# A change to a kernel

A Trainium2 kernel in Tile for eight cores. Each change is traced through the code before it is run; then its result is given, and at the end why.

## The inputs

From the reference program:

~~~python
D_MODEL = 2048
BATCH = 1
SEQ = 256
DEPTH = 1
RWKV_HEAD_DIM = 64
RWKV_HEADS = (D_MODEL // 2) // RWKV_HEAD_DIM
RWKV_DIM = RWKV_HEADS * RWKV_HEAD_DIM
DECAY_LORA = 64
ICLR_LORA = 64
GATE_LORA = 160
ATTN_HEAD_DIM = 64
ATTN_Q_HEADS = (D_MODEL // 2) // ATTN_HEAD_DIM
ATTN_KV_HEADS = max(1, ATTN_Q_HEADS // 8)
ATTN_GROUP = ATTN_Q_HEADS // ATTN_KV_HEADS
WINDOW = 128
FFN_DIM = 4 * D_MODEL
NORM_EPS = 1e-6
RWKV_GN_EPS = 64e-5
N_BRANCHES = 2
RWKV_COLS = 3 * RWKV_DIM + DECAY_LORA + ICLR_LORA + GATE_LORA
ATTN_Q_COLS = ATTN_Q_HEADS * ATTN_HEAD_DIM
ATTN_KV_COLS = ATTN_KV_HEADS * ATTN_HEAD_DIM
ATTN_COLS = ATTN_Q_COLS + 2 * ATTN_KV_COLS
GATE_COLS = N_BRANCHES * D_MODEL
IN_COLS = RWKV_COLS + ATTN_COLS + GATE_COLS
kernel_name = "hybrid_rwkv7_swa_sink_alibi_block"
_first_inputs = setup_float32
~~~

The reference program's inputs, by name, type and shape, before any split over the cores:

~~~text
x: bfloat16 [1, 256, 2048]
c: bfloat16 [1, 2048]
w_ada: bfloat16 [1, 2048, 12288]
b_ada: bfloat16 [1, 12288]
norm1_gain: bfloat16 [1, 2048]
w_in: bfloat16 [1, 2048, 8736]
b_in: bfloat16 [1, 8736]
rwkv_mix: bfloat16 [1, 3360]
rwkv_w0: bfloat16 [1, 1024]
rwkv_w2: bfloat16 [1, 64, 1024]
rwkv_a0: bfloat16 [1, 1024]
rwkv_a2: bfloat16 [1, 64, 1024]
rwkv_g2: bfloat16 [1, 160, 1024]
rwkv_k_k: bfloat16 [1, 1024]
rwkv_k_a: bfloat16 [1, 1024]
rwkv_r_k: bfloat16 [1, 16, 64]
rwkv_ln_w: bfloat16 [1, 1024]
rwkv_ln_b: bfloat16 [1, 1024]
attn_sinks: bfloat16 [1, 16]
w_branch_rwkv: bfloat16 [1, 1024, 2048]
w_branch_attn: bfloat16 [1, 1024, 2048]
w_out: bfloat16 [1, 2048, 2048]
norm2_gain: bfloat16 [1, 2048]
w_up: bfloat16 [1, 2048, 8192]
w_down: bfloat16 [1, 8192, 2048]
final_gain: bfloat16 [2048]
~~~

## The kernel

This version passes the check below. Parts that the changes do not touch are left out, as marked.

~~~python
import numpy as np
import ml_dtypes
import concourse.bass as bass
from concourse import mybir
BF = mybir.dt.bfloat16
F32 = mybir.dt.float32
ALU = mybir.AluOpType
ACT = mybir.ActivationFunctionType
AX = mybir.AxisListType
GROUPS = [list(range(8))]
ALL = ("core_a", "core_b", "hbm")
KAPPA = float(np.exp(-0.5))
NEG = -1e30
def input_shard_spec():
    col3 = (None, None, ALL)
    return {
        "rwkv_w0": (None, ALL), "rwkv_a0": (None, ALL), "rwkv_k_k": (None, ALL), "rwkv_k_a": (None, ALL),
        "rwkv_ln_w": (None, ALL), "rwkv_ln_b": (None, ALL), "rwkv_r_k": (None, ALL, None),
        "rwkv_w2": col3, "rwkv_a2": col3, "rwkv_g2": col3,
        "attn_sinks": (None, ALL),
        "w_branch_rwkv": col3, "w_branch_attn": col3, "w_out": col3, "w_up": col3,
        "w_down": (None, ALL, None),
        "norm2_gain": (None, ALL), "final_gain": (ALL,),
    }
def _tables():
    p = np.arange(128)[:, None]
    f = np.arange(128)[None, :]
    ident = (p == f)
    blk = (p // 64 == f // 64)
    strict_st = (f > p)
    incl_st = (f >= p)
    strict_ts = (f < p)
    d0 = p - f
    d1 = p + 128 - f
    b0 = np.where(d0 >= 0, -d0, NEG)
    b1a = np.where((d1 >= 0) & (d1 < 128), -d1, NEG)
    b1b = np.where(d0 >= 0, -d0, NEG)
    dup = (p % 64 == f % 64) & (p < 64)
    centre = ident - blk / 64.0
    cat = np.concatenate([ident, blk, strict_st, incl_st, strict_ts, dup, b0, b1a, b1b, centre], axis=1)
    percore = np.zeros((8, 128, 8), np.float32)
    for c in range(8):
        for q in range(36):
            j = 36 * c + q
            if j < 64:
                v = (1.0, 1.0, 0.0, 0.0)
            elif j < 128:
                v = (0.0, 0.0, 0.0, 1.0)
            else:
                v = (0.5, 0.5, 0.5, 0.0)
            percore[c, q, :4] = v
        for h in range(2):
            percore[c, :, 4 + h] = 2.0 ** (-8.0 * (2 * c + h + 1) / 16)
    return cat.astype(np.float32).astype(ml_dtypes.bfloat16), percore
def kernel(tc, ins, outs):
    nc = tc.nc
    V, S, T, G, SY = nc.vector, nc.scalar, nc.tensor, nc.gpsimd, nc.sync
    out = outs[0]
    cat_np, percore_np = _tables()
    cat_d = nc.inline_tensor(cat_np, name="tabc")
    per_d = nc.inline_tensor(percore_np, name="tabp")
    pid = SY.partition_id()
    with tc.sbuf_pool(name="co", bufs=1) as co, tc.sbuf_pool(name="wt", bufs=8) as wt, \
            tc.sbuf_pool(name="tp", bufs=2) as tp, \
            tc.psum_pool(name="mm", bufs=2) as mm, tc.psum_pool(name="rw", bufs=3) as rw, \
            tc.psum_pool(name="xa", bufs=1) as xa, tc.psum_pool(name="tr", bufs=2) as tr:
        def big(n, shape=(128, 256), dt=F32, tag=None):
            return co.tile(list(shape), dt, name=n, tag=tag or n)
        modS = big("modS", (128, 4))
        modG = big("modG", (128, 8, 4))
        loS = big("loS", (36, 256), BF)
        loG = big("loG", (36, 8, 256), BF)
        yaG = big("yaG", (128, 8, 256), BF)
        yrG = [big(f"yrG{h}", (128, 8, 128), BF) for h in range(2)]
        meG = [big(f"meG{h}", (128, 8, 256), BF) for h in range(2)]
        xG = [big(f"xG{h}", (128, 8, 262), BF) for h in range(2)]
        rsG = [[meG[h][:, 2 * g:2 * g + 2, :].rearrange("p r f -> p (r f)").rearrange("p (r f) -> p r f", r=8)
                for g in range(4)] for h in range(2)]
        fiG = [[big(f"fiG{h}{g}", (128, 8, 64), BF) for g in range(4)] for h in range(2)]
        sqG = [big(f"sqG{h}", (128, 8, 2), BF) for h in range(2)]
        shared = [modG, loG, yaG] + yrG + meG + xG + fiG[0] + fiG[1] + sqG
        paced = []
        SYNC = mybir.DependencyInfo(mybir.DependencyClass.Sync, mybir.DependencyReason.DATA)
        def load(dst, src, after=None, depth=0, eng=SY):
            i = eng.dma_start(out=dst, in_=src)
            i = getattr(i, "ins", i)
            if after is not None:
                tc.add_manual_dep(i, getattr(after, "ins", after).name, SYNC, reason="keep the DMA rings free for an exchange")
            if depth:
                if len(paced) >= depth:
                    tc.add_manual_dep(i, paced[-depth].name, SYNC, reason="bounded DMA queue")
                paced.append(i)
            return i
        def row(ap):
            return ap.rearrange("(o d) -> o d", o=1)
        def load_half(t, src, depth=3, after=None):
            for q in range(2):
                load(t[:, q * 8:(q + 1) * 8, :], src[:, q * 8:(q + 1) * 8, :], after if q == 0 else None, depth)
        def wtile(shape=(128, 16, 256)):
            return wt.tile(list(shape), BF, name="w")
        wadaT = ins["w_ada"][0].rearrange("(p k) (s d) -> p k s d", k=16, s=6)
        def load_ada(s, depth=3, after=None):
            t = wtile()
            load_half(t, wadaT[:, :, s, bass.ds(pid * 256, 256)], depth, after)
            return t
        with tc.manual_schedule():
            zer = big("zer", (128, 384), BF)
            V.memset(zer[:], 0.0)
            mhalf = big("mhalf", (128, 4))
            V.memset(mhalf[:], -0.5)
            one1 = big("one1", (128, 1), BF)
            V.memset(one1[:], 1.0)
            onesf = big("onesf", (128, 128))
            V.memset(onesf[:], 1.0)
            LW = big("LW", (36, 10, 128), BF)
            V.memset(LW[:], 0.0)
            wlh = big("wlh", (128, 16, 100), BF)
            V.memset(wlh[:, :, 36:64], 0.0)
            cum = big("cum", (128, 2, 129))
            V.memset(cum[:, :, 0:1], 0.0)
            xS = [big(f"xS{a}", (128, 262), BF) for a in range(2)]
            for a in range(2):
                for m in range(2):
                    V.memset(xS[a][:, m * 130 + 129:m * 130 + 130], 0.0)
            x_t = big("x_t", (128, 2, 2048), BF)
            load(x_t[:, 0], ins["x"][0, 0:128, :])
            idt = big("idt", (128, 256), BF)
            load(idt[:], cat_d[:, 0:256], eng=S)
            ident = idt[:, 0:128]
            blk = idt[:, 128:256]
            c_t = big("c_t", (128, 16), BF)
            load(c_t[:], ins["c"][0].rearrange("(p k) -> p k", k=16), eng=S)
            VQ = big("VQ", (6, 128), BF)
            VP = big("VP", (7, 128), BF)
            for i, n in enumerate(["rwkv_w0", "rwkv_a0", "rwkv_k_k", "rwkv_k_a", "rwkv_ln_w", "rwkv_ln_b"]):
                load(VP[i:i + 1, :], ins[n][:, :], eng=G)
            load(VP[6:7, :], ins["rwkv_r_k"].rearrange("o h d -> o (h d)"), eng=G)
            w2, a2, g2 = ins["rwkv_w2"][0], ins["rwkv_a2"][0], ins["rwkv_g2"][0]
            load(LW[0:36, 0, :], w2[0:36, :], eng=G)
            load(LW[0:28, 1, :], w2[36:64, :], eng=G)
            load(LW[28:36, 2, :], a2[0:8, :], eng=G)
            load(LW[0:36, 3, :], a2[8:44, :], eng=G)
            load(LW[0:20, 4, :], a2[44:64, :], eng=G)
            load(LW[20:36, 5, :], g2[0:16, :], eng=G)
            load(LW[0:36, 6:10, :], g2[16:160, :].rearrange("(r p) f -> p r f", p=36), eng=G)
            ada = {}
            ada[1] = load_ada(1, 0)
            VR = big("VR", (28, 128), BF)
            load(VR[0:16, :], ins["norm1_gain"][0].rearrange("(k p) -> k p", p=128))
            bada = ins["b_ada"][0].rearrange("(s d) -> s d", s=6)
            for m in range(2):
                load(VR[16 + 6 * m:22 + 6 * m, :], bada[:, bass.ds(pid * 256 + m * 128, 128)])
            ada[0] = load_ada(0, 0)
            junk = wtile((128, 2, 2048))
            winT = ins["w_in"][0].rearrange("(k p) f -> p k f", p=128)
            w_lo = big("w_lo", (128, 16, 36), BF)
            load(w_lo[:], winT[:, :, bass.ds(pid * 36 + 3072, 36)])
            load(x_t[:, 1], ins["x"][0, 128:256, :])
            VL = big("VL", (2, 36), BF)
            b_in = ins["b_in"][0]
            mix = ins["rwkv_mix"][0]
            load(VL[0:1, :], row(b_in[bass.ds(pid * 36 + 3072, 36)]))
            load(VL[1:2, :], row(mix[bass.ds(pid * 36 + 3072, 36)]))
            per = big("per", (128, 8))
            load(per[:], per_d[bass.ds(pid, 1)].rearrange("o p f -> (o p) f"))
            load(VQ[0:3, :], b_in[0:3072].rearrange("(j d) -> j d", j=3)[:, bass.ds(pid * 128, 128)])
            load(VQ[3:6, :], mix[0:3072].rearrange("(j d) -> j d", j=3)[:, bass.ds(pid * 128, 128)])
            with tc.collective(replica_groups=GROUPS, shared_outs=[t[:] for t in shared], sems=20) as cc:
                sems = list(cc.sems)
                def gather(dst, src):
                    s = sems.pop(0)
                    inc = cc.remote_dma_broadcast_einops(dst[:], src, remote_sem=s, repeat="R p f -> S p R f")
                    cc.wait_inc(s, inc, acquire=[dst[:]])
                    gate_of.append(G.memset(gate[:], 0.0))
                    return gate_of[-1]
                gate_of = []
                gate = big("gate", (1, 1))
                xT = big("hT", (128, 2, 16, 128), BF)
                rsb1 = big("rsb1")
                identf = big("identf", (128, 128))
                ssq1 = [tp.tile([128, 1], F32, name="ssq") for _ in range(2)]
                def x_transpose(a, q, on_act):
                    pt = mm.tile([128, 8, 128], BF, name="mm")
                    for k in range(8):
                        T.transpose(pt[:, k, :], x_t[:, a, (q * 8 + k) * 128:(q * 8 + k + 1) * 128], ident)
                    dst = xT[:, a, q * 8:(q + 1) * 8, :]
                    if on_act is None:
                        return pt
                    if on_act:
                        S.copy(dst, pt[:])
                    else:
                        V.tensor_copy(dst, pt[:])
                def x_ssq(a):
                    S.activation(junk[:, a], x_t[:, a], ACT.Square, accum_out=ssq1[a][:])
                def x_pow(a):
                    V.tensor_scalar(ssq1[a][:], ssq1[a][:], 1.0 / 2048, 1e-6, ALU.mult, ALU.add)
                    G.tensor_tensor(ssq1[a][:], ssq1[a][:], mhalf[:, 0:1], ALU.pow)
                def x_rsb(a):
                    rb = tp.tile([128, 128], F32, name="rb", tag="gsq")
                    V.tensor_scalar(rb[:], identf[:], 0.0, ssq1[a][:], ALU.mult, ALU.add)
                    prb = tr.tile([128, 128], F32, name="tr")
                    T.matmul(prb[:], rb[:], identf[:], start=True, stop=True)
                    S.copy(rsb1[:, a * 128:(a + 1) * 128], prb[:])
                XX = xa.tile([128, 512], F32, name="X")
                X = XX[:, 0:384]
                def warm(n):
                    for _ in range(n):
                        T.matmul(X, zer[:, 0:128], zer[:, 0:384], start=True, stop=True, skip_group_check=True)
                def keep(n):
                    for _ in range(n):
                        T.matmul(XX[:, 384:512], zer[:, 0:128], zer[:, 0:128], start=True, stop=True, skip_group_check=True)
                warm(8)
                ct = big("ct", (128, 16))
                cact = big("cact", (128, 16, 2), BF)
                S.activation(ct[:], c_t[:], ACT.Tanh, scale=0.5)
                V.tensor_scalar(ct[:], ct[:], 0.5, 0.5, ALU.mult, ALU.add)
                V.tensor_tensor(ct[:], c_t[:], ct[:], ALU.mult)
                V.tensor_copy(cact[:, :, 0], ct[:])
                V.tensor_tensor(cact[:, :, 1], ct[:], cact[:, :, 0], ALU.subtract)
                V.tensor_copy(identf[:], ident)
                x_transpose(0, 0, False)
# ... lines 222 to 225 left out
                VRT = big("VRT", (128, 28))
                def ada_cols(s, dst):
                    ps = tr.tile([128, 2, 2], F32, name="tr")
                    for m in range(2):
                        for k in range(16):
                            T.matmul(ps[:, m, :], ada[s][:, k, m * 128:(m + 1) * 128], cact[:, k, :], start=k == 0, stop=k == 15)
                    V.tensor_tensor(dst, ps[:, :, 0], VRT[:, 16 + s:28:6], ALU.add)
                    return V.tensor_tensor(dst, ps[:, :, 1], dst, ALU.add)
                ps1 = rw.tile([128, 2, 2], F32, name="rw")
# ... lines 235 to 237 left out
                pvr = tr.tile([128, 28], BF, name="tr")
# ... lines 239 to 242 left out
                ps0 = [rw.tile([128, 2], F32, name="rw") for _ in range(2)]
# ... lines 244 to 262 left out
                VB = big("VB", (8, 128), BF)
# ... lines 264 to 283 left out
                wlf = co.tile([128, 16, 36], F32, name="wlf", tag="x1")
                shh = big("shh", (128, 8, 2, 2), BF)
                G.tensor_copy(shh[:, :, :, 0], modG[:, :, 0:2])
                G.tensor_tensor(shh[:, :, :, 1], modG[:, :, 0:2], shh[:, :, :, 0], ALU.subtract)
                V.tensor_tensor(wlf[:, 0:8], w_lo[:, 0:8], sgk[:, 0:8].unsqueeze(2).to_broadcast([128, 8, 36]), ALU.mult)
                G.tensor_tensor(wlf[:, 8:16], w_lo[:, 8:16], sgk[:, 8:16].unsqueeze(2).to_broadcast([128, 8, 36]), ALU.mult)
                for k0 in (0, 8):
                    ks = slice(k0, k0 + 8)
                    V.tensor_copy(wlh[:, ks, 0:36], wlf[:, ks])
                    V.tensor_tensor(wlh[:, ks, 64:100], wlf[:, ks], wlh[:, ks, 0:36], ALU.subtract)
                    if k0 == 0:
                        x_pow(1)
# ... lines 296 to 300 left out
                def scale_x(lo, hi):
                    for k in range(lo, hi):
                        V.tensor_scalar(xs[:, k, 0:256].rearrange("p (a t) -> p a t", a=2), xT[:, :, k, :], sgn[:, k // 2, k % 2:k % 2 + 1], None, ALU.mult)
                def scale_act(*ks):
                    for k in ks:
                        S.activation(xs[:, k, 0:256].rearrange("p (a t) -> p a t", a=2), xT[:, :, k, :], ACT.Copy, scale=sgn[:, k // 2, k % 2:k % 2 + 1])
                warm(1)
                plc = tr.tile([36, 2], F32, name="tr")
                for k in range(16):
                    T.matmul(plc[:], w_lo[:, k, :], shh[:, k // 2, k % 2, :], start=k == 0, stop=k == 15)
                pvl = tr.tile([36, 2], BF, name="tr")
                T.transpose(pvl[:], VL[:], ident[0:2, 0:2])
                plo = rw.tile([100, 256], F32, name="rw")
                for a in range(2):
                    ko = list(range(16)) if a == 0 else list(range(8, 16)) + list(range(8))
                    for k in ko:
                        T.matmul(plo[:, a * 128:(a + 1) * 128], wlh[:, k, :], xT[:, a, k, :], start=k == ko[0], stop=k == ko[-1])
                for k in (13, 14, 15):
                    G.tensor_scalar(xs[:, k, 0:256].rearrange("p (a t) -> p a t", a=2), xT[:, :, k, :], sgn[:, k // 2, k % 2:k % 2 + 1], None, ALU.mult)
                prb = tr.tile([128, 128], F32, name="tr")
                rb = tp.tile([128, 128], F32, name="rb", tag="gsq")
# ... lines 322 to 329 left out
                pvq = tr.tile([128, 13], BF, name="tr")
# ... lines 331 to 334 left out
                lo_l = co.tile([36, 256], F32, name="lo_l", tag="th")
                S.copy(lo_l[:], plo[64:100, :])
                S.copy(rsb1[:, 128:256], prb[:])
                lo_s = co.tile([36, 256], F32, name="lo_s", tag="kkn")
# ... lines 339 to 341 left out
                def proj(w, order=range(16)):
                    ps = mm.tile([128, 257], F32, name="mm")
                    order = list(order)
                    for k in order:
                        T.matmul(ps[:], w[:, k, :], xs[:, k, 0:257], start=k == order[0], stop=k == order[-1])
                    return ps
                def proj_steps(w, box, lo=0, step=4, x=xs):
                    ps = mm.tile([128, 257], F32, name="mm")
                    for k in range(16):
                        T.matmul(ps[:], w[:, k, lo:lo + 128], x[:, k, 0:257], start=k == 0, stop=k == 15)
                        if k == 15:
                            box.append(ps)
                        if k % step == step - 1:
                            yield
                def normed(ps, bias):
                    c = tp.tile([128, 1], F32, name="pc", bufs=4)
                    V.tensor_tensor(c[:], ps[:, 256:257], bias, ALU.add)
                    t = tp.tile([128, 256], F32, name="shT", bufs=2)
                    V.tensor_tensor(t[:], ps[:, 0:256], rsb1[:], ALU.mult)
                    return t, c
                def shift_a(ps, n, c, om, dve=None):
                    P = tp.tile([n, 257], F32, name="shP", bufs=2)
                    V.tensor_tensor(P[:, 1:257], ps[:, 0:256], rsb1[0:n, :], ALU.mult)
                    V.tensor_scalar(P[:, 0:1], c, -1.0, None, ALU.mult)
                    t = tp.tile([n, 256], F32, name="shT", bufs=2)
                    if dve:
                        dve.tensor_scalar(t[:], P[:, 1:257], om, c, ALU.mult, ALU.add)
                    else:
                        S.activation(t[:], P[:, 1:257], ACT.Identity, scale=om, bias=c)
                    return P, t
                def shift_b(Pt, mixv, dst):
                    P, t = Pt
                    V.scalar_tensor_tensor(dst, P[:, 0:256], mixv, t[:], ALU.mult, ALU.add)
                lo_f = co.tile([36, 256], F32, name="lo_f", tag="sw")
                scale_act(9, 8, 7)
                Plo = tp.tile([36, 257], F32, name="shP", bufs=2)
                V.tensor_tensor(Plo[:, 1:257], lo_s[:], rsb1[0:36, :], ALU.mult)
                V.tensor_scalar(Plo[:, 0:1], clo[:], -1.0, None, ALU.mult)
                tlo = tp.tile([36, 256], F32, name="shT", bufs=2)
# ... lines 381 to 384 left out
                KK, RK, LNW, LNB = vq[:, 8:9], vq[:, 12:13], vq[:, 10:11], vq[:, 11:12]
# ... lines 386 to 388 left out
                lo_t = co.tile([36, 256], F32, name="lo_t", tag="th")
                S.activation(lo_t[:], lo_f[:], ACT.Tanh, scale=per[0:36, 0:1])
                lo_b = co.tile([36, 256], F32, name="lo_b", tag="kkn")
                V.tensor_scalar(lo_b[:], lo_f[:], per[0:36, 3:4], per[0:36, 2:3], ALU.mult, ALU.add)
# ... lines 393 to 424 left out
                def rkv_a(ps, j, dve=None):
                    c = tp.tile([128, 1], F32, name="pc", bufs=4)
                    V.tensor_tensor(c[:], ps[:, 256:257], vq[:, j:j + 1], ALU.add)
                    return shift_a(ps, 128, c[:], omm[:, j:j + 1], dve)
                def rkv_b(Pt, j):
                    t = big(f"rkv{j}", dt=BF)
                    shift_b(Pt, vq[:, 3 + j:4 + j], t[:])
                    return t
# ... lines 433 to 436 left out
                ksq = big("ksq", dt=BF)
                S.activation(ksq[:], kT[:], ACT.Square, scale=KK)
                pz = rw.tile([128, 256], F32, name="rw")
                for i, r in enumerate((0, 1)):
                    T.matmul(pz[:], LW[:, i, :], loG[:, r, :], start=i == 0, stop=i == 1)
                pa = rw.tile([128, 256], F32, name="rw")
                for i, r in enumerate((1, 2, 3)):
                    T.matmul(pa[:], LW[:, 2 + i, :], loG[:, r, :], start=i == 0, stop=i == 2)
                pss = rw.tile([128, 2, 2], F32, name="rw")
# ... lines 446 to 448 left out
                sw = big("sw")
                S.activation(sw[:], pz[:], ACT.Tanh, scale=0.5, bias=hv[:, 0:1])
                rn = big("rn", (128, 2, 2))
                V.tensor_scalar(rn[:], pss[:], 1e-24, None, ALU.max)
                G.tensor_tensor(rn[:].rearrange("p a h -> p (a h)"), rn[:].rearrange("p a h -> p (a h)"), mhalf[:], ALU.pow)
                vT = rkv_b(Ptv, 2)
                th = big("th")
                S.activation(th[:], pa[:], ACT.Tanh, scale=0.5, bias=hv[:, 1:2])
                pq_ = mm.tile([128, 257], F32, name="mm")
                def proj_q(ks):
                    for k in ks:
                        T.matmul(pq_[:], w_q[:, k, :], xs[:, k, 0:257], start=k == 0, stop=k == 15)
                proj_q(range(0, 4))
                pvt = mm.tile([128, 2, 128], F32, name="mm")
# ... lines 463 to 468 left out
                for h in range(2):
                    t = tp.tile([128, 384], F32, name="abias")
                    G.tensor_scalar(t[:], ndist, per[:, 4 + h:5 + h], None, ALU.mult)
                    abias.append(t)
                def attention():
# ... lines 474 to 479 left out
                    pkd = tr.tile([128, 256], F32, name="tr")
# ... lines 481 to 483 left out
                    pva = tr.tile([128, 2, 128], BF, name="tr")
# ... lines 485 to 495 left out
                    def scores(h):
                        p0 = 64 * h
                        ps = tr.tile([128, 384], F32, name="tr")
                        T.matmul(ps[:, 0:128], qT[p0:p0 + 64, 0:128], kd[p0:p0 + 64, 0:128], start=True, stop=True)
                        T.matmul(ps[:, 128:384], qT[p0:p0 + 64, 128:256], kd[p0:p0 + 64, 0:256], start=True, stop=True)
                        return ps
                    def biased(h, ps):
                        s = tp.tile([128, 384], F32, name="as")
                        V.scalar_tensor_tensor(s[:], ps[:], 0.125, abias[h][:], ALU.mult, ALU.add)
                        return s
                    def maxima(h, s):
                        V.tensor_reduce(mx[:, h, 0:1], s[:, 0:128], AX.X, ALU.max)
                        V.tensor_reduce(mx[:, h, 1:2], s[:, 128:384], AX.X, ALU.max)
                        V.tensor_scalar(mx[:, h], mx[:, h], sinkf[:, h:h + 1], -1.0, ALU.max, ALU.mult)
                        V.tensor_scalar(sd[:, h], mx[:, h], sinkf[:, h:h + 1], None, ALU.add)
                    def expo_a(h, s):
                        S.activation(sd[:, h], sd[:, h], ACT.Exp)
                        Pm = tp.tile([128, 384], BF, name="aP")
                        S.activation(Pm[:, 0:128], s[:, 0:128], ACT.Exp, bias=mx[:, h, 0:1], accum_out=den[:, h, 0:1])
                        return Pm
                    def expo_b(h, s, Pm):
                        S.activation(Pm[:, 128:384], s[:, 128:384], ACT.Exp, bias=mx[:, h, 1:2], accum_out=den[:, h, 1:2])
                    def turned(Pm):
                        pPT = tr.tile([128, 3, 128], BF, name="tr")
                        for j in range(3):
                            T.transpose(pPT[:, j, :], Pm[:, j * 128:(j + 1) * 128], ident)
                        PT = tp.tile([128, 3, 128], BF, name="aPT")
                        V.tensor_copy(PT[:], pPT[:])
                        return PT
                    def values(h, PT):
                        psO = tr.tile([128, 2, 64], F32, name="tr")
                        T.matmul(psO[:, 0, :], PT[:, 0, :], va[:, 0, :], start=True, stop=True)
                        T.matmul(psO[:, 1, :], PT[:, 1, :], va[:, 0, :], start=True, stop=False)
                        T.matmul(psO[:, 1, :], PT[:, 2, :], va[:, 1, :], start=False, stop=True)
                        V.tensor_tensor(den[:, h], den[:, h], sd[:, h], ALU.add)
                        V.reciprocal(den[:, h], den[:, h])
                        V.tensor_tensor(Oa[:, :, h], psO[:], den[:, h].unsqueeze(2).to_broadcast([128, 2, 64]), ALU.mult)
# ... lines 533 to 548 left out
                    PT = turned(Pm)
# ... lines 550 to 555 left out
                    PT = turned(Pm)
# ... lines 557 to 559 left out
                    pOT = tr.tile([128, 2, 128], BF, name="tr")
# ... lines 561 to 567 left out
                def gates(j):
                    for m in range(2):
                        box = []
                        yield from proj_steps(w_g[j], box, m * 128, 2, xn)
                        p = box.pop()
                        c = tp.tile([128, 1], F32, name="pc", bufs=4)
                        V.tensor_scalar(c[:], p[:, 256:257], vq[:, 15 + 2 * j + m:16 + 2 * j + m], 0.5, ALU.add, ALU.mult)
                        t = big(f"gth{j}{m}")
                        S.activation(t[:], p[:, 0:256], ACT.Tanh, scale=0.5, bias=c[:])
                        gth[j][m] = t
                rbox = []
                def fillers():
                    yield from proj_steps(w_rkv[0], rbox, 0, 2)
                    yield from gates(0)
                    yield from gates(1)
                fill = fillers()
                att = attention()
                def f(n=0, m=0):
                    for _ in range(m):
                        next(att, None)
                    for _ in range(n):
                        next(fill, None)
# ... lines 590 to 594 left out
                prn = rw.tile([128, 2, 128], F32, name="rw")
                for a in range(2):
                    rnb = tp.tile([128, 128], F32, name="rnb", tag="gsq")
                    V.tensor_copy(rnb[:].rearrange("p (h j) -> p h j", h=2), rn[:, a].unsqueeze(2).to_broadcast([128, 2, 64]))
                    T.matmul(prn[:, a, :], rnb[:], identf[:], start=True, stop=True)
                pg = rw.tile([128, 256], F32, name="rw")
                for i, r in enumerate((3, 4, 5, 6, 7)):
                    T.matmul(pg[:], LW[:, 5 + i, :], loG[:, r, :], start=i == 0, stop=i == 4)
                proj_q(range(6, 9))
# ... lines 604 to 608 left out
                for a in range(2):
                    S.activation(E1[:, a], cum[:, a], ACT.Exp, scale=-KAPPA / 2, bias=bp[:, a:a + 1])
                for a in range(2):
                    S.activation(E2[:, a], cum[:, a, 1:129], ACT.Exp, scale=KAPPA / 2, bias=bp[:, 2 + a:3 + a])
                kkn = big("kkn")
                V.scalar_tensor_tensor(kkn[:], kT[:], KK, prn[:].rearrange("p a t -> p (a t)"), ALU.mult, ALU.mult)
# ... lines 615 to 624 left out
                ssc = big("ssc", (128, 1))
                S.activation(ssc[:], cum[:, 1, 64:65], ACT.Exp, scale=-KAPPA / 2)
                def halves(ap):
                    return ap.rearrange("p (a t) -> p a t", a=2)
                AR = big("AR", (128, 2, 2, 128), BF)
                BT = big("BT", (128, 2, 128), BF)
                KT = big("KT", (128, 2, 128), BF)
# ... lines 632 to 634 left out
                PB, QB, KB = [None, None], [None, None], [None, None]
                def m_st(h, L, which, pool=rw, nm="rw"):
                    p0 = 64 * h
                    ps = pool.tile([128, 2, 128], F32, name=nm)
                    for a in range(2):
                        T.matmul(ps[0:64, a], L[p0:p0 + 64, a, 0:64], AR[p0:p0 + 64, a, which], start=True, stop=True)
                        T.matmul(ps[64:128, a, 64:128], L[p0:p0 + 64, a, 64:128], AR[p0:p0 + 64, a, which, 64:128], start=True, stop=True)
                        T.matmul(ps[64:128, a, 0:64], L[p0:p0 + 64, a, 64:128], zer[p0:p0 + 64, 0:64], start=True, stop=True)
                    return ps
                def m_ev(ps, o, which):
                    V.tensor_tensor(o[:, :, which * 128:(which + 1) * 128], ps[:],
                                    mask2[:, which * 128:(which + 1) * 128].unsqueeze(1).to_broadcast([128, 2, 128]), ALU.mult)
                def m_ts(h, pool=rw, nm="rw"):
                    p0 = 64 * h
                    ps = pool.tile([128, 2, 128], F32, name=nm)
                    for a in range(2):
                        T.matmul(ps[64:128, a, :], AR[p0:p0 + 64, a, 0, 64:128], BT[p0:p0 + 64, a, :], start=True, stop=True)
                        T.matmul(ps[0:64, a, 0:64], AR[p0:p0 + 64, a, 0, 0:64], BT[p0:p0 + 64, a, 0:64], start=True, stop=True)
                        T.matmul(ps[0:64, a, 64:128], AR[p0:p0 + 64, a, 0, 0:64], zer[p0:p0 + 64, 0:64], start=True, stop=True)
                    return ps
                def m_tsev(ps, o):
                    V.tensor_tensor(o[:], ps[:], mts.unsqueeze(1).to_broadcast([128, 2, 128]), ALU.mult)
# ... lines 657 to 662 left out
                pvb = tr.tile([128, 8], BF, name="tr")
# ... lines 664 to 676 left out
                def xcopy():
                    Xb = tp.tile([128, 384], BF, name="Xb")
                    S.copy(Xb[:], X)
                    return Xb
                def apply(Q, Xb):
                    for h in range(2):
                        T.matmul(X[:, h * 64:h * 64 + 64], Q[h][0], Xb[:, h * 64:h * 64 + 64], start=False, stop=True, skip_group_check=True)
                        T.matmul(X[:, 128:384].rearrange("p (a c) -> p a c", a=2)[:, :, h * 64:h * 64 + 64], Q[h][1],
                                 Xb[:, 128:384].rearrange("p (a c) -> p a c", a=2)[:, :, h * 64:h * 64 + 64],
                                 start=False, stop=True, skip_group_check=True)
                Qo = None
                for st in range(6):
                    pq = rw.tile([128, 4, 128], F32, name="rw")
# ... lines 690 to 692 left out
                    if st < 5:
                        pp = rw.tile([128, 4, 128], F32, name="rw")
# ... lines 695 to 710 left out
                    qn = tp.tile([128, 4, 128], BF, name="qn", bufs=3)
                    V.tensor_copy(qn[:], pq[:])
                    if st < 5:
                        pn = tp.tile([128, 4, 128], BF, name="pn")
# ... lines 715 to 720 left out
                    if st == 1:
# ... lines 722 to 724 left out
                        pbk = tr.tile([128, 2, 128], BF, name="tr")
                        T.transpose(pbk[:, 0, :], BT[:, 0, :], ident)
                        T.transpose(pbk[:, 1, :], KT[:, 0, :], ident)
                        BK = big("BK", (128, 2, 128), BF)
# ... lines 729 to 761 left out
                pbn = rw.tile([128, 256], F32, name="rw")
# ... lines 763 to 769 left out
                psS = rw.tile([128, 128], F32, name="rw")
                T.matmul(psS[:], BK[:, 1, :], Vc[:, 0, :], start=True, stop=False)
                T.matmul(psS[:], BK[:, 0, :], Xf[:, 0:128], start=False, stop=True)
                pwt = tr.tile([128, 128], BF, name="tr")
                T.transpose(pwt[:], Xf[:, 256:384], ident)
                WT = big("WT", (128, 128), BF)
# ... lines 776 to 780 left out
                psY0 = rw.tile([128, 128], F32, name="rw")
                for h in range(2):
                    c0 = slice(h * 64, h * 64 + 64)
                    T.matmul(psY0[:, c0], KB[h][:, 0, 128:256], Vc[:, 0, c0], start=True, stop=False)
                    T.matmul(psY0[:, c0], QB[h][:, 0, 128:256], Xf[:, c0], start=False, stop=True)
                def gn_sq(psY):
                    sq = tp.tile([128, 128], F32, name="gsq")
                    S.activation(sq[:], psY[:], ACT.Square)
                    return sq
                def gn_a(sq):
                    ss = tp.tile([128, 2], F32, name="gss")
                    V.tensor_reduce(ss[:], sq[:].rearrange("p (h i) -> p h i", h=2), AX.X, ALU.add)
                    V.tensor_scalar(ss[:], ss[:], 1.0 / 64, 64e-5, ALU.mult, ALU.add)
                    G.tensor_tensor(ss[:], ss[:], mhalf[:, 0:2], ALU.pow)
                    return ss
                def gn_b(psY, ss):
                    yn = tp.tile([128, 128], BF, name="gyn")
                    V.tensor_tensor(yn[:].rearrange("p (h i) -> p h i", h=2), psY[:].rearrange("p (h i) -> p h i", h=2),
                                    ss[:].unsqueeze(2).to_broadcast([128, 2, 64]), ALU.mult)
                    pyT = rw.tile([128, 128], BF, name="rw")
                    T.transpose(pyT[:], yn[:], ident)
                    return pyT
                def gn_c(a, pyT):
                    t = tp.tile([128, 128], F32, name="gt")
                    V.scalar_tensor_tensor(t[:], pyT[:], LNW, bvl[:, a * 128:(a + 1) * 128], ALU.mult, ALU.add)
                    yS = big(f"yrS{a}", (128, 128), BF)
                    V.scalar_tensor_tensor(yS[:], t[:], LNB, gT[:, a * 128:(a + 1) * 128], ALU.add, ALU.mult)
                    return gather(yrG[a], yS[:])
# ... lines 809 to 814 left out
                psY1 = rw.tile([128, 128], F32, name="rw")
                T.matmul(psY1[:], AR[:, 1, 1, :], Sb[:], start=True, stop=False, skip_group_check=True)
                for h in range(2):
                    c0 = slice(h * 64, h * 64 + 64)
                    T.matmul(psY1[:, c0], KB[h][:, 1, 128:256], Vc[:, 1, c0], start=False, stop=False, skip_group_check=True)
                ss0 = gn_a(sq0)
                f(0, 1)
                f(2)
                for h in range(2):
                    c0 = slice(h * 64, h * 64 + 64)
                    T.matmul(psY1[:, c0], QB[h][:, 1, 128:256], U1[:, c0], start=False, stop=h == 1, skip_group_check=True)
                sq1 = gn_sq(psY1)
                f(0, 1)
# ... lines 828 to 844 left out
                def load_uh(j, q, after=None):
                    if q == 0:
                        w_u.append(wtile())
                    load(w_u[j][:, q * 8:(q + 1) * 8, :], uw[:, q * 8:(q + 1) * 8, j * 256:(j + 1) * 256], after, 3)
# ... lines 849 to 854 left out
                pxo = tr.tile([128, 2, 2, 128], BF, name="tr")
# ... lines 856 to 861 left out
                for a in range(2):
                    for m in range(2):
                        ps = mm.tile([128, 128], F32, name="mm")
                        for k in range(8):
                            T.matmul(ps[:], w_br[0][:, k, m * 128:(m + 1) * 128], yrG[a][:, k, :], start=k == 0, stop=k == 7)
                        t = tp.tile([128, 128], F32, name="mg0", bufs=4)
                        V.scalar_tensor_tensor(t[:], gth[0][m][:, a * 128:(a + 1) * 128], 1.0, ps[:], ALU.add, ALU.mult)
                        mr.append(t)
                for a in range(2):
                    meS = big(f"meS{a}", (128, 2, 128), BF)
                    for m in range(2):
                        ps = mm.tile([128, 128], F32, name="mm")
# ... lines 874 to 877 left out
                        V.tensor_tensor(meS[:, m, :], t, mr[2 * a + m][:], ALU.add)
                    go = gather(meG[a], meS[:].rearrange("p m t -> p (m t)"))
                load_uh(0, 1, go)
                load_uh(1, 0)
# ... lines 882 to 891 left out
                sq2 = [tp.tile([128, 2, 128], BF, name="sq2") for _ in range(2)]
                def wo_mm(a, m):
                    ps = mm.tile([128, 128], F32, name="mm")
                    for k in range(16):
                        T.matmul(ps[:], w_o[:, k, m * 128:(m + 1) * 128], meG[a][:, k // 2, (k % 2) * 128:(k % 2) * 128 + 128],
                                 start=k == 0, stop=k == 15)
                    return ps
                def wo_ev(a, m, ps):
                    V.scalar_tensor_tensor(x1[:, a, m], ps[:], gt1[:, m:m + 1], xoT[:, m, a, :], ALU.mult, ALU.add)
                    S.activation(sq2[a][:, m], x1[:, a, m], ACT.Square)
                    V.tensor_scalar(xS[a][:, m * 130:m * 130 + 128], x1[:, a, m], g2s[:, m:m + 1], None, ALU.mult)
                def wo_end(a):
                    pq = tr.tile([128, 1], F32, name="tr")
                    for m in range(2):
                        T.matmul(pq[:], sq2[a][:, m], one1[:], start=m == 0, stop=m == 1)
                    V.tensor_copy(xS[a][:, 260:261], pq[:])
                    V.tensor_tensor(xS[a][:, 261:262], pq[:], xS[a][:, 260:261], ALU.subtract)
                    return gather(xG[a], xS[a][:])
                wo_ev(0, 0, wo_mm(0, 0))
                wo_ev(0, 1, wo_mm(0, 1))
                po = wo_mm(1, 0)
                wo_end(0)
                wo_ev(1, 0, po)
                wo_ev(1, 1, wo_mm(1, 1))
                warm(2)
                go = wo_end(1)
                load_uh(1, 1, go)
                for j in (2, 3):
                    for q in range(2):
                        load_uh(j, q)
                w_d = []
                for j in range(4):
                    t = wtile((128, 2, 2048))
                    for q in range(2):
                        load(t[:, q, :], ins["w_down"][0].rearrange("(k p) f -> p k f", p=128)[:, 2 * j + q, :], None, 3)
                    w_d.append(t)
                ada[5] = load_ada(5)
                load(fgb[:], ins["final_gain"][:].partition_broadcast(128))
                xt = big("xt", (128, 2, 256), tag="wlh")
                act = co.tile([128, 8, 256], BF, name="act", tag="hT")
                s2 = big("s2", (128, 8))
                rsb2 = [None, None]
                def up_norm_a(a):
                    ssq = tp.tile([128, 1], F32, name="ssq")
                    V.tensor_reduce(ssq[:], xG[a][:, :, 260:262], AX.XY, ALU.add)
                    V.tensor_scalar(ssq[:], ssq[:], 1.0 / 2048, 1e-6, ALU.mult, ALU.add)
                    G.tensor_tensor(ssq[:], ssq[:], mhalf[:, 0:1], ALU.pow)
                    rb = tp.tile([128, 128], F32, name="rb", tag="gsq")
                    V.tensor_scalar(rb[:], identf[:], 0.0, ssq[:], ALU.mult, ALU.add)
                    return rb
                def up_norm_b(a, rb):
                    prb = tr.tile([128, 128], F32, name="tr")
                    T.matmul(prb[:], rb[:], identf[:], start=True, stop=True)
                    rsb = tp.tile([128, 128], F32, name="rsb", tag="gt")
                    S.copy(rsb[:], prb[:])
                    rsb2[a] = rsb
                def up_mm(a, f, pool=mm, nm="mm"):
                    n = 129 if a == 0 else 128
                    ps = pool.tile([128, 129], F32, name=nm)
                    for k in range(16):
                        T.matmul(ps[:, 0:n], w_u[f // 2][:, k, (f % 2) * 128:(f % 2) * 128 + 128],
                                 xG[a][:, k // 2, (k % 2) * 130:(k % 2) * 130 + n], start=k == 0, stop=k == 15)
                    return ps
                def up_ev(a, f, ps):
                    if a == 0:
                        V.tensor_copy(s2[:, f:f + 1], ps[:, 128:129])
                    t = tp.tile([128, 128], F32, name="upt", bufs=2)
                    V.tensor_tensor(t[:], ps[:, 0:128], rsb2[a][:], ALU.mult)
                    S.activation(t[:], t[:], ACT.Relu, bias=s2[:, f:f + 1])
                    S.activation(act[:, f, a * 128:(a + 1) * 128], t[:], ACT.Square)
                rb = up_norm_a(0)
                u = [up_mm(0, 0), up_mm(0, 1)]
                up_norm_b(0, rb)
                up_ev(0, 0, u[0])
                rb = up_norm_a(1)
                up_ev(0, 1, u[1])
                u = [up_mm(1, 0, rw, "rw"), up_mm(1, 1, rw, "rw")]
                up_norm_b(1, rb)
                up_ev(1, 0, u[0])
                up_ev(1, 1, u[1])
                pxt = rw.tile([128, 2, 2, 128], F32, name="rw")
                for a in range(2):
                    for m in range(2):
                        T.transpose(pxt[:, a, m, :], x1[:, a, m], identf[:])
                S.copy(xt[:], pxt[:].rearrange("p a m c -> p a (m c)"))
                for f0 in range(2, 8, 2):
                    for a in range(2):
                        for f in (f0, f0 + 1):
                            up_ev(a, f, up_mm(a, f))
                gt2 = big("gt2", tag="kkn")
                def second_gate():
                    g5 = big("g5", (128, 2))
                    ada_cols(5, g5[:])
                    pg2 = rw.tile([128, 2, 128], F32, name="rw")
                    for m in range(2):
                        dg = tp.tile([128, 128], F32, name="dg", tag="gsq")
                        V.tensor_scalar(dg[:], identf[:], g5[:, m:m + 1], None, ALU.mult)
                        T.matmul(pg2[:, m, :], onesf[:], dg[:], start=True, stop=True)
                    S.copy(gt2[:], pg2[:].rearrange("p m c -> p (m c)"))
                ov = out[0].rearrange("(a p) f -> p a f", p=128)
                ot2 = co.tile([128, 2, 8, 256], BF, name="ot2", tag="x_t")
                x3 = [big(f"x3{a}", tag=("km", "bn")[a]) for a in range(2)]
                fisem = [sems.pop(0), sems.pop(0)]
                finc = [0, 0]
                def down_acc(a, gs, pools):
                    ps = [p.tile([128, 512], F32, name=n) for p, n in pools]
                    for f in range(8):
                        for i, g in enumerate(gs):
                            T.matmul(ps[i][:], act[:, f, a * 128:(a + 1) * 128],
                                     w_d[f // 2][:, f % 2, :].rearrange("p (s g c) -> p s g c", s=8, g=4)[:, :, g, :], start=f == 0, stop=f == 7)
                    return ps
                def down_out(a, g, ps):
                    pS = tp.tile([128, 512], BF, name="rsS", bufs=4)
                    S.copy(pS[:], ps[:])
                    s = sems.pop(0)
                    inc = cc.remote_dma_broadcast_einops(rsG[a][g], pS[:], remote_sem=s, rearrange="R p (S f) -> S p R f")
                    cc.wait_inc(s, inc, acquire=[rsG[a][g]])
                def down_mm(a, g):
                    down_out(a, g, down_acc(a, (g,), [(mm, "mm")])[0])
                ssg = big("ssg", (128, 2, 4))
                def red(a, g):
                    sm = tp.tile([128, 64], F32, name="sm")
                    V.tensor_reduce(sm[:], rsG[a][g].rearrange("p r f -> p f r"), AX.X, ALU.add)
                    c0 = slice(g * 64, g * 64 + 64)
                    V.tensor_tensor(sm[:], sm[:], gt2[:, c0], ALU.mult)
                    V.tensor_tensor(x3[a][:, c0], sm[:], xt[:, a, c0], ALU.add)
                    sq3 = tp.tile([128, 64], F32, name="sq3")
                    S.activation(sq3[:], x3[a][:, c0], ACT.Square, accum_out=ssg[:, a, g:g + 1])
                    fS = tp.tile([128, 64], BF, name="fS", bufs=4)
                    V.tensor_tensor(fS[:], x3[a][:, c0], fgb[:, c0], ALU.mult)
                    finc[a] += cc.remote_dma_broadcast_einops(fiG[a][g][:], fS[:], remote_sem=fisem[a], repeat="R p f -> S p R f")
                def red_end(a):
                    ss3 = tp.tile([128, 1], F32, name="ss3")
                    V.tensor_reduce(ss3[:], ssg[:, a], AX.X, ALU.add)
                    sqS = tp.tile([128, 2], BF, name="sqS")
                    V.tensor_copy(sqS[:, 0:1], ss3[:])
                    V.tensor_tensor(sqS[:, 1:2], ss3[:], sqS[:, 0:1], ALU.subtract)
                    finc[a] += cc.remote_dma_broadcast_einops(sqG[a][:], sqS[:], remote_sem=fisem[a], repeat="R p f -> S p R f")
                    cc.wait_inc(fisem[a], finc[a], acquire=[t[:] for t in fiG[a]] + [sqG[a][:]])
                def final_a(a):
                    ssq = tp.tile([128, 1], F32, name="ssq")
                    V.tensor_reduce(ssq[:], sqG[a][:], AX.XY, ALU.add)
                    V.tensor_scalar(ssq[:], ssq[:], 1.0 / 2048, 1e-6, ALU.mult, ALU.add)
                    G.tensor_tensor(ssq[:], ssq[:], mhalf[:, 0:1], ALU.pow)
                    return ssq
                def final_b(a, ssq):
                    ot = ot2[:, a]
                    for g in range(4):
                        o = ot[:, :, g * 64:g * 64 + 64]
                        if g == 3:
                            S.activation(o, fiG[a][g][:], ACT.Copy, scale=ssq[:])
                        else:
                            V.tensor_scalar(o, fiG[a][g][:], ssq[:], None, ALU.mult)
                    SY.dma_start(out=ov[:, a, :], in_=ot.rearrange("p r f -> p (r f)"))
                ps = down_acc(0, (0, 1, 2), [(mm, "mm"), (mm, "mm"), (rw, "rw")])
                for g in range(3):
                    down_out(0, g, ps[g])
                down_mm(0, 3)
                second_gate()
                red(0, 0)
                down_mm(1, 0)
                red(0, 1)
                red(0, 2)
                red(0, 3)
                red_end(0)
                down_mm(1, 1)
                red(1, 0)
                ssq = final_a(0)
                down_mm(1, 2)
                final_b(0, ssq)
                red(1, 1)
                down_mm(1, 3)
                red(1, 2)
                red(1, 3)
                red_end(1)
                ssq = final_a(1)
                final_b(1, ssq)
~~~

## The check

Each version is built for the chip and then run in the instruction-level simulator with its race detector on. The run must end, and the outputs must be finite and agree with the reference within bounds. A version can fail by a data race, a semaphore race, a deadlock, NaN or inf, wrong values, a read of memory that it has not written, or a refusal by the build. The simulator fills memory that was never written with NaN and refuses most reads of bytes that still belong to an earlier tile. Tile gives a tile its slot at its first write; tiles of one tag take their slots in the order in which the code first writes them, while other ready work may be reordered; a deadlock over slots is found when the kernel is built.

## Change 1, to the kernel above

~~~diff
--- before.py
+++ after.py
@@ -76,8 +76,9 @@
         xG = [big(f"xG{h}", (128, 8, 262), BF) for h in range(2)]
         rsG = [[meG[h][:, 2 * g:2 * g + 2, :].rearrange("p r f -> p (r f)").rearrange("p (r f) -> p r f", r=8)
                 for g in range(4)] for h in range(2)]
-        fiG = [[big(f"fiG{h}{g}", (128, 8, 64), BF) for g in range(4)] for h in range(2)]
-        sqG = [big(f"sqG{h}", (128, 8, 2), BF) for h in range(2)]
+        PIECES = (((0, 2), (2, 2)), ((0, 2), (2, 1), (3, 1)))
+        fiG = [[big(f"fiG{h}{g}", (128, 8, 64 * n), BF) for g, n in PIECES[h]] for h in range(2)]
+        sqG = [big(f"sqG{h}", (128, 8, 1)) for h in range(2)]
         shared = [modG, loG, yaG] + yrG + meG + xG + fiG[0] + fiG[1] + sqG
         paced = []
         SYNC = mybir.DependencyInfo(mybir.DependencyClass.Sync, mybir.DependencyReason.DATA)
@@ -1008,61 +1009,64 @@
                     cc.wait_inc(s, inc, acquire=[rsG[a][g]])
                 def down_mm(a, g):
                     down_out(a, g, down_acc(a, (g,), [(mm, "mm")])[0])
-                ssg = big("ssg", (128, 2, 4))
-                def red(a, g):
-                    sm = tp.tile([128, 64], F32, name="sm")
-                    V.tensor_reduce(sm[:], rsG[a][g].rearrange("p r f -> p f r"), AX.X, ALU.add)
-                    c0 = slice(g * 64, g * 64 + 64)
+                def red_a(a, i):
+                    g, n = PIECES[a][i]
+                    sm = tp.tile([128, 64 * n], F32, name="sm", tag="mg0", bufs=4)
+                    src = meG[a][:, 2 * g:2 * g + 2 * n, :].rearrange("p r f -> p (r f)").rearrange("p (g r f) -> p g f r", g=n, r=8)
+                    V.tensor_reduce(sm[:].rearrange("p (g f) -> p g f", g=n), src, AX.X, ALU.add)
+                    return sm
+                def red_b(a, i, sm):
+                    g, n = PIECES[a][i]
+                    c0 = slice(g * 64, (g + n) * 64)
                     V.tensor_tensor(sm[:], sm[:], gt2[:, c0], ALU.mult)
                     V.tensor_tensor(x3[a][:, c0], sm[:], xt[:, a, c0], ALU.add)
-                    sq3 = tp.tile([128, 64], F32, name="sq3")
-                    S.activation(sq3[:], x3[a][:, c0], ACT.Square, accum_out=ssg[:, a, g:g + 1])
-                    fS = tp.tile([128, 64], BF, name="fS", bufs=4)
+                    fS = tp.tile([128, 64 * n], BF, name="fS", tag="sq2", bufs=2)
                     V.tensor_tensor(fS[:], x3[a][:, c0], fgb[:, c0], ALU.mult)
-                    finc[a] += cc.remote_dma_broadcast_einops(fiG[a][g][:], fS[:], remote_sem=fisem[a], repeat="R p f -> S p R f")
+                    finc[a] += cc.remote_dma_broadcast_einops(fiG[a][i][:], fS[:], remote_sem=fisem[a], repeat="R p f -> S p R f")
                 def red_end(a):
-                    ss3 = tp.tile([128, 1], F32, name="ss3")
-                    V.tensor_reduce(ss3[:], ssg[:, a], AX.X, ALU.add)
-                    sqS = tp.tile([128, 2], BF, name="sqS")
-                    V.tensor_copy(sqS[:, 0:1], ss3[:])
-                    V.tensor_tensor(sqS[:, 1:2], ss3[:], sqS[:, 0:1], ALU.subtract)
+                    sq3 = tp.tile([128, 256], F32, name="sq3", tag="shT")
+                    sqS = tp.tile([128, 1], F32, name="sqS")
+                    S.activation(sq3[:], x3[a][:], ACT.Square, scale=float(2048 ** -0.5), accum_out=sqS[:])
                     finc[a] += cc.remote_dma_broadcast_einops(sqG[a][:], sqS[:], remote_sem=fisem[a], repeat="R p f -> S p R f")
                     cc.wait_inc(fisem[a], finc[a], acquire=[t[:] for t in fiG[a]] + [sqG[a][:]])
                 def final_a(a):
                     ssq = tp.tile([128, 1], F32, name="ssq")
                     V.tensor_reduce(ssq[:], sqG[a][:], AX.XY, ALU.add)
-                    V.tensor_scalar(ssq[:], ssq[:], 1.0 / 2048, 1e-6, ALU.mult, ALU.add)
-                    G.tensor_tensor(ssq[:], ssq[:], mhalf[:, 0:1], ALU.pow)
+                    G.scalar_tensor_tensor(ssq[:], ssq[:], 1e-6, mhalf[:, 0:1], ALU.add, ALU.pow)
                     return ssq
                 def final_b(a, ssq):
                     ot = ot2[:, a]
-                    for g in range(4):
-                        o = ot[:, :, g * 64:g * 64 + 64]
-                        if g == 3:
-                            S.activation(o, fiG[a][g][:], ACT.Copy, scale=ssq[:])
-                        else:
-                            V.tensor_scalar(o, fiG[a][g][:], ssq[:], None, ALU.mult)
-                    SY.dma_start(out=ov[:, a, :], in_=ot.rearrange("p r f -> p (r f)"))
+                    for r in (slice(0, 4), slice(4, 8)):
+                        for i, (g, n) in enumerate(PIECES[a]):
+                            o = ot[:, r, g * 64:(g + n) * 64]
+                            if g + n == 4:
+                                S.activation(o, fiG[a][i][:, r], ACT.Copy, scale=ssq[:])
+                            else:
+                                V.tensor_scalar(o, fiG[a][i][:, r], ssq[:], None, ALU.mult)
+                        if a == 1:
+                            SY.dma_start(out=ov[:, a, r.start * 256:r.stop * 256], in_=ot[:, r].rearrange("p r f -> p (r f)"))
+                    if a == 0:
+                        SY.dma_start(out=ov[:, a, :], in_=ot.rearrange("p r f -> p (r f)"))
                 ps = down_acc(0, (0, 1, 2), [(mm, "mm"), (mm, "mm"), (rw, "rw")])
                 for g in range(3):
                     down_out(0, g, ps[g])
-                down_mm(0, 3)
+                down_out(0, 3, down_acc(0, (3,), [(rw, "rw")])[0])
                 second_gate()
-                red(0, 0)
+                sm0 = red_a(0, 0)
                 down_mm(1, 0)
-                red(0, 1)
-                red(0, 2)
-                red(0, 3)
+                sm1 = red_a(0, 1)
+                red_b(0, 0, sm0)
+                red_b(0, 1, sm1)
+                down_mm(1, 1)
                 red_end(0)
-                down_mm(1, 1)
-                red(1, 0)
+                down_mm(1, 2)
+                sm0 = red_a(1, 0)
+                red_b(1, 0, sm0)
                 ssq = final_a(0)
-                down_mm(1, 2)
+                down_mm(1, 3)
                 final_b(0, ssq)
-                red(1, 1)
-                down_mm(1, 3)
-                red(1, 2)
-                red(1, 3)
+                red_b(1, 1, red_a(1, 1))
+                red_b(1, 2, red_a(1, 2))
                 red_end(1)
                 ssq = final_a(1)
                 final_b(1, ssq)
~~~

### Trace

1. The hunks, in order.
 - Hunk 1: `PIECES` is added. `fiG` becomes two tiles for h=0, (128,8,128) each, and three for h=1, (128,8,128), (128,8,64) and (128,8,64). `sqG` becomes F32 (128,8,1). `shared` is shorter.
 - Hunk 2, `red`: split into `red_a` (sum over ranks, tile `sm` under tag `mg0`, bufs 4) and `red_b` (gate, residual, `fS` under tag `sq2`, bufs 2, send). `ssg` and the per-piece squares go.
 - Hunk 2, `red_end`: one `ACT.Square` over `x3[a]` with scale 2048^-0.5, junk output `sq3` under tag `shT`, accumulator into F32 `sqS`.
 - Hunk 2, `final_a`: `G.scalar_tensor_tensor` with add and pow. `final_b`: two rank halves, and for a=1 two output DMAs.
 - Hunk 2, the sequence: `down_out(0, 3, ...)` uses an `rw` bank; reductions and down products are interleaved anew.

2. `fiG` and `sqG` sizes. For h=0, 2 × 8·128·2 = 4096 bytes; before, 4 × 1024 = 4096. For h=1, 2048+1024+1024 = 4096. `sqG` is 8·4 = 32 bytes against 8·2·2 = 32. Nothing grows, and `ssg` and the tags `sm`, `sq3` and `fS` vanish. Names run over `fiG00`, `fiG02`, `fiG10`, `fiG12`, `fiG13`, so no two tiles share a tag.

3. `red_a` indexing. `down_out` sends into `rsG[a][g]`, which is `meG[a][:, 2g:2g+2, :]` flattened to 512 elements and read as r=8, f=64. `red_a` takes `meG[a][:, 2 * g:2 * g + 2 * n, :]`, 512n elements, as `(g r f)` with g=n, r=8, hence f=64.
 - Piece (0,2): element 512·g + 64·r + f, the same place as `rsG[a][0]` and `rsG[a][1]`.
 - Piece (2,1), rows 4:6: 512 elements, g of size 1.
 - Piece (3,1), rows 6:8.
 The reduction runs over r, the last axis, and gives (128, n, 64), matching `sm[:].rearrange("p (g f) -> p g f", g=n)`. The operand has three free dims. BF input sums into an F32 output.

4. Are all bytes that `red_a` reads already awaited? Each `down_out` issues `cc.wait_inc(s, inc, acquire=[rsG[a][g]])` on its own semaphore. Before `red_a(0, 0)` and `red_a(0, 1)`: g=0..3 of a=0 are all sent and awaited. Before `red_a(1, 0)`: `down_mm(1, 0)`, `(1, 1)` and `(1, 2)`; it needs g=0,1. Before `red_a(1, 1)`: g=2 came from `down_mm(1, 2)`. Before `red_a(1, 2)`: g=3 came from `down_mm(1, 3)`. A remote write to rows 4:6 of `meG[1]` may be in flight while rows 0:4 are read; the byte ranges are disjoint. The alias between the `rsG` view and `meG` is one tensor, so the dependence is by bytes of that tensor.

5. Does the arrival in `meG` still follow its old readers? Remote cores send `rsG` only after they consumed `xG`, and this core sends `xS[a]` after the `wo_mm` products that read `meG[a]`. The order there is not altered.

6. Pool slots of `mg0`. Four `mr` tiles, then five `sm`. The `mr` tiles are last read in the `meS` sums, long before. `sm` four deep: the fifth, `red_a(1, 2)`, reuses that of `red_a(0, 0)`, read by `red_b(0, 0)` earlier. At most two are live. Size is 512 bytes or less, equal to the tag's old tile.

7. `sq2` slots. The old tiles are (128,2,128) BF, 512 bytes; `fS` needs at most 256. Both `sq2` are read by the matmuls of `wo_end`, finished earlier in order. Then fS(0,0), fS(0,1), fS(1,0), fS(1,1), fS(1,2). The third and fourth reuse slots of sends made before `red_end(0)`'s wait. The fifth reuses fS(1,0)'s slot, before `red_end(1)` waits on `fisem[1]`.
 Can the multiply into fS(1,2) overwrite a source still being sent? The send takes `fS[:]` as a traced operand, so the slot's release depends on that accessor. The wait in `red_end` counts arrivals, not outgoing reads, so it was not what protected the source. Nor is a cycle shown: the send of fS(1,0) needs no later instruction of this core. How the send reports local completion is not printed, so a residual doubt stays.

8. `shT` for `sq3`: (128,256) F32, the same shape as the projection tiles of that tag, pool depth 2 as before. Old `shT` tiles are all consumed in the mixing phase. Only two `sq3` are made.

9. Semaphore values of `fisem`. For a=0 there are 2 piece sends and 1 sum send; for a=1, 3 and 1. `finc[a]` adds each returned `inc`, and the only wait, after the last send, takes the full total. No wait sits at a partial value. `fisem` are still two pops, and `down_out` still pops eight, so the twenty semaphores are not exceeded by the change. The acquire list covers all tiles of `fiG[a]` and `sqG[a]`.

10. Arithmetic. `Square(x · 2048^-0.5)` summed over 256 columns gives a core's share divided by 2048. All 256 columns of `x3[a]` are written: 0:128 and 128:256 for a=0; 0:128, 128:192 and 192:256 for a=1. `final_a` sums eight shares into the mean, adds 1e-6 and raises to `mhalf` = -0.5. F32 replaces the high/low BF pair, so precision is not lost. The accumulator output goes to `sqS`, allocated F32; the Trainium skill, on activation tables, says it adds the fp32 results along the free dim.

11. `G.scalar_tensor_tensor(ssq, ssq, 1e-6, mhalf[:, 0:1], add, pow)`. All operands are SBUF, F32, [128,1]; no PSUM reaches GpSimd. The in-place pow on G with `mhalf` occurs already through `tensor_tensor`, and two-op `tensor_scalar` on G occurs too. Whether the fused form is taken on this engine the Trainium skill does not say; it is the one new instruction form. The preceding V reduction of `ssq` is an ordinary tracked dependence, and the readers in `final_b` follow it.

12. The `sqG` send: `repeat="R p f -> S p R f"` with f=1. Destination (128,8,1) F32, source (128,1) F32: dtypes match, so no cast. The 4 bytes per partition equal the former pair's.

13. `final_b`. For r = 0:4, `ot[:, r, g*64:(g+n)*64]` is (128,4,64n), and `fiG[a][i][:, r]` is (128,4,64n). Pieces cover columns 0:256 for both a. For a=1 the first DMA carries columns 0:1024 and the second 1024:2048; both are disjoint, and the second half's writes do not touch the first DMA's source. For a=0 a single DMA follows both halves.

14. PSUM. `ps[2]` holds one `rw` slot, `down_out(0, 3)` a second, `pg2` of `second_gate` a third; three exist, and each is 2 KiB or less. Every one is emptied by an `S.copy`. `mm` carries one down product at a time from a=1 on.
 `gt2` is written in `second_gate()` before the first `red_b`; `red_a(0, 0)` does not read it.

15. Cross-core waiting. `red_end(0)` waits for every core's a=0 sends. Each core makes those sends before its own wait, needing only `rsG[0]` data, which all cores sent earlier. `down_mm(1, 1)` before it and `down_mm(1, 2)` after it add no backward edge.

16. Weighing. No ordering, index or count fault was found. The riskiest new access is the fS(1,2) write over fS(1,0), held by the traced read in `cc.remote_dma_broadcast_einops(fiG[a][i][:], fS[:], ...)`. Next is the fused GpSimd instruction, whose acceptance stays unconfirmed and would be a build refusal. The forecast is that the version passes.

Verdict before the run: it passes the check (chance of passing: 75 in 100).

### Result

The version was refused by the build.

~~~text
ValueError: I-2085: Engine Pool is invalid for TensorScalarPtr instruction. Must be DVE. A scalar_tensor_tensor runs only on the Vector engine (DVE), and the compiler refuses the program. Use nc.vector.scalar_tensor_tensor
~~~

## Trying a fix

The message refuses a `scalar_tensor_tensor` (a TensorScalarPtr instruction) on engine Pool and says that it must be DVE. The only printed one issued on `G` is in `final_a`, where change 1 folded the addition of 1e-6 and the power into `G.scalar_tensor_tensor`. Step 11 left this form open, and it is the fault. The other printed `scalar_tensor_tensor` calls all use `V`. A repair has to compute (ssq + 1e-6) ** -0.5 without that form. Moving the fused call to `V` would bring in a power on the Vector engine, which no printed line uses. An addition by `V.tensor_scalar`, followed by `G.tensor_tensor` with `mhalf` and `ALU.pow`, uses forms the passing kernel has. The factor 1/2048 must stay out, because `red_end` already squares with scale 2048 ** -0.5.

~~~diff
--- before.py
+++ after.py
@@ -1033,5 +1033,6 @@
                     ssq = tp.tile([128, 1], F32, name="ssq")
                     V.tensor_reduce(ssq[:], sqG[a][:], AX.XY, ALU.add)
-                    G.scalar_tensor_tensor(ssq[:], ssq[:], 1e-6, mhalf[:, 0:1], ALU.add, ALU.pow)
+                    V.tensor_scalar(ssq[:], ssq[:], 1e-6, None, ALU.add)
+                    G.tensor_tensor(ssq[:], ssq[:], mhalf[:, 0:1], ALU.pow)
                     return ssq
                 def final_b(a, ssq):
~~~

The patch removes the refused instruction and keeps the value: the shares already sum to the mean, 1e-6 is added once, and Pool raises to -0.5. Tile orders both in-place steps by their use of `ssq`, and no tile or semaphore count changes. The remaining risk is a fault the build refusal hid, chiefly in the reused `sq2`, `mg0` and `shT` slots or the new send order. The trace gives no sign of one, so a pass is likely. Chance of passing: 87 in 100.

The patched version passed the check.

The run confirms that the build accepts the patched version and that it passes the check; the patched version was not run on a chip. The patch cures the fault. It gives up only the fused form of the add and the power, so `final_a` issues one more instruction. The scaled `Square`, the piece sizes and the new order of sends all stay.

## Why change 1 failed

The deciding rule comes from the message: a `scalar_tensor_tensor` runs only on the Vector engine, whatever its operands are. Before the change `final_a` kept to it by having no such instruction: a two-op `V.tensor_scalar` did the scaling and the add, and `G.tensor_tensor` took the power. The build refuses the failing version, so no program exists.

The trace in hindsight. Step 11 reached the line but left the engine open. It checked memory, dtype and shape, called the form unconfirmed, and step 16 ranked it behind the slot of `fS` and forecast a pass. Step 11 also supported itself with "two-op `tensor_scalar` on G occurs too". The printed `G.tensor_scalar` calls all pass `None` as second scalar with only `ALU.mult`; the two-op calls written on a named engine are on `V`, and the two-op `dve.tensor_scalar` in `shift_a` takes its engine from callers that are not printed. The printed code therefore does not support that claim. The printed kernel before the change gives a clue: each `scalar_tensor_tensor` is on `V`, while the calls on `G` are only `memset`, `tensor_copy`, `tensor_tensor`, one-op `tensor_scalar` and DMA starts. That is a clue, not the rule.

Steps 7, 9 and 15 place a wait where `cc.wait_inc` stands in `red_end`, and step 4 does the same for `down_out` when it calls the pieces "sent and awaited" before `red_a`. By default the call executes nothing; this core's later accesses to the acquired buffers wait, here the reads in `final_a` and `final_b`, and for `down_out` the reads in `red_a`. The count in step 9 and step 15's conclusion that no cycle arises stand: the patched version keeps the same sends and waits, and it passed.

To carry over. When an edit adds a `scalar_tensor_tensor` or moves one to another engine, as in fusing two instructions into one, check which engine issues it: the build accepts that instruction only on the Vector engine, whatever the operands are.
